# A change to a kernel

A Trainium2 kernel in raw Bass. Each change is traced through the code before it is run; then its result is given, and at the end why.

## The inputs

From the reference program:

~~~python
D_MODEL = 1024
BATCH = 1
SEQ = 512
DEPTH = 2
DEC_BATCH = 8
DEC_SEQ = 4
PAST_LEN = 256
PAGE_SIZE = 128
N_MIXERS = 2
CONV_EXPAND = 2
D_CONV = CONV_EXPAND * D_MODEL
CONV_WIDTH = 31
CONV_STATE = CONV_WIDTH - 1
N_HEADS = 16
HEAD_DIM = D_MODEL // N_HEADS
N_KV_GROUPS = 4
HEADS_PER_GROUP = N_HEADS // N_KV_GROUPS
D_ATTN = N_HEADS * HEAD_DIM
D_KV = N_KV_GROUPS * HEAD_DIM
CMP_BLOCK = 32
CMP_STRIDE = 16
CMP_HIDDEN = 2 * HEAD_DIM
SEL_BLOCK = 64
N_SELECT = 16
WINDOW = 512
N_BRANCH = 3
N_KV_SLOTS = 6
N_PAGED_SLOTS = 4
Q_BLOCK = 64
NSA_IN = 2 * D_ATTN + N_KV_SLOTS * D_KV + N_BRANCH * N_HEADS
N_CONV_LAYERS = (DEPTH + 1) // 2
N_NSA_LAYERS = DEPTH // 2
NORM_EPS = 1e-6
FORCE_SCORE = 1e4
kernel_name = "conformer_conv_nsa_hybrid_step"
_drawn_inputs = setup_inputs
def setup_inputs(seed: int = 0) -> dict:
    key = jax.random.key(seed)
    ks = jax.random.split(key, 24)
    nrm = lambda k, shape, sc: jax.random.normal(k, shape, jnp.float32) * sc
    n_pages = PAST_LEN // PAGE_SIZE
    n_used = DEC_BATCH * n_pages
    n_pool = (5 * n_used + 3) // 4
    perm = jax.random.permutation(ks[0], n_pool)
    page_table = perm[:n_used].reshape(DEC_BATCH, n_pages).astype(jnp.int32)
    win_keep = min(WINDOW, PAST_LEN)
    return {
        "x_prompt": nrm(ks[1], (BATCH, SEQ, D_MODEL), 1.0),
        "x_sample": nrm(ks[2], (DEC_BATCH, DEC_SEQ, D_MODEL), 1.0),
        "cache_kv": nrm(ks[3], (N_NSA_LAYERS, n_pool, PAGE_SIZE, N_PAGED_SLOTS, N_KV_GROUPS, HEAD_DIM), 1.0),
        "state_kv_win": nrm(ks[4], (N_NSA_LAYERS, DEC_BATCH, win_keep, 2, N_KV_GROUPS, HEAD_DIM), 1.0),
        "state_conv": nrm(ks[5], (N_CONV_LAYERS, DEC_BATCH, CONV_STATE, D_CONV), 0.5),
        "page_table": page_table,
        "norm_g": 1.0 + nrm(ks[6], (DEPTH, D_MODEL), 0.02),
        "final_norm_g": 1.0 + nrm(ks[7], (D_MODEL,), 0.02),
        "conv_w_in": nrm(ks[8], (N_CONV_LAYERS, D_MODEL, 3 * D_CONV), D_MODEL ** -0.5),
        "conv_dw_w": nrm(ks[9], (N_CONV_LAYERS, CONV_WIDTH, D_CONV), CONV_WIDTH ** -0.5),
        "conv_dw_b": nrm(ks[10], (N_CONV_LAYERS, D_CONV), 0.02),
        "conv_ln_g": 1.0 + nrm(ks[11], (N_CONV_LAYERS, D_CONV), 0.02),
        "conv_ln_b": nrm(ks[12], (N_CONV_LAYERS, D_CONV), 0.02),
        "conv_w_out": nrm(ks[13], (N_CONV_LAYERS, D_CONV, D_MODEL), D_CONV ** -0.5),
        "nsa_w_in": nrm(ks[14], (N_NSA_LAYERS, D_MODEL, NSA_IN), D_MODEL ** -0.5),
        "nsa_w_out": nrm(ks[15], (N_NSA_LAYERS, D_ATTN, D_MODEL), D_ATTN ** -0.5),
        "nsa_cmp_pe": nrm(ks[16], (N_NSA_LAYERS, 2, CMP_BLOCK, HEAD_DIM), 0.1),
        "nsa_cmp_w1": nrm(ks[17], (N_NSA_LAYERS, 2, CMP_BLOCK, HEAD_DIM, CMP_HIDDEN), (CMP_BLOCK * HEAD_DIM) ** -0.5),
        "nsa_cmp_w2": nrm(ks[18], (N_NSA_LAYERS, 2, CMP_HIDDEN, HEAD_DIM), CMP_HIDDEN ** -0.5),
    }
def setup_inputs(seed=0):
    import zlib
    import numpy as np
    out = dict(_drawn_inputs(seed))
    spreads = {}
    factors = {'final_norm_g': 2.865,
     'conv_dw_b': 3.995,
     'conv_ln_g': 7.023,
     'conv_ln_b': 8.0,
     'nsa_cmp_pe': 3.658}
    for name, (base, spread) in spreads.items():
        noise = np.random.default_rng([zlib.crc32(name.encode()), seed]).standard_normal(out[name].shape)
        drawn = base * np.exp(spread * noise) if base else spread * noise
        out[name] = jnp.asarray(drawn.astype(out[name].dtype))
    for name, factor in factors.items():
        out[name] = (out[name] * factor).astype(out[name].dtype)
    return out
~~~

## The kernel

This version passes the check below. Parts that the changes do not touch are left out, as marked.

~~~python
import numpy as np
import concourse.bass as bass
from concourse import mybir
from contextlib import ExitStack
F32 = mybir.dt.float32
F32R = mybir.dt.float32r
I32 = mybir.dt.int32
ACT = mybir.ActivationFunctionType
ALU = mybir.AluOpType
AX = mybir.AxisListType
P = 128
D = 1024
KT = D // P
NP_, NS_ = 512, 32
T = NP_ + NS_
# ... lines 16 to 46 left out
VTOK = 2 * GROUPS * HD + GL
VH = VTOK // 2
# ... lines 49 to 56 left out
SAMPLE_WIN = 8
# ... lines 58 to 62 left out
def sample_unit(v):
    w, br = divmod(v, 2) if v < SAMPLE_WIN else (v - SAMPLE_WIN, 2)
    return w // 2, w % 2, br
def build(nc, io):
    ctx = ExitStack()
    with ctx:
        def at(name, shape, offset, dt=F32):
            return nc.alloc_sbuf_tensor_at(name, shape, dt, offset=offset)
        def sem(name):
            return ctx.enter_context(nc.semaphore(name))
        ROW = T * 4
        o = BASE
        X = at("X", [P, KT, T], o); o += KT * ROW
        SM = o; o += 12288
        HR = o; o += KT * ROW
        W1R = o; o += 16384
        G0 = o; o += 2 * KT * ROW
        G1 = o
        NR = 229344 - 4 * ROW
# ... lines 82 to 84 left out
        gains = at("gains", [P, 3, KT], s); s += 96
# ... lines 86 to 93 left out
        rstd4 = at("rstd4", [P, Q], NR + ROW)
        sq = at("sq", [P, 2, T], NR + 2 * ROW)
        Hh = at("Hh", [P, KT, T], HR, F32R)
        Xl = at("Xl", [P, KT, T], BASE, F32R)
        ringAh = at("ringAh", [P, 3, KT, P], W1R, F32R)
        diag = at("diag", [P, 2, PTAPS // NSH, NCG, 32], W1R + 3 * KT * P * 4)
        diag_last = at("diag_last", [P, PTAPS_LAST // NSH, NCG, 32], W1R)
        C = at("C", [P, CT, T], G0)
        s = G1
        Z1 = at("Z1", [P, CT, T], s); s += CT * ROW
# ... lines 104 to 108 left out
        sig = at("sig", [P, 2, T], s); s += 2 * ROW
        acc = at("acc", [P, NP_], s); s += NP_ * 4
        prod = at("prod", [P, 32, NS_], s); s += 32 * NS_ * 4
        mid = [at("mid0", [P, NP_], NR + 2 * ROW), at("mid1", [P, NP_], NR + 2 * ROW + NP_ * 4),
               at("mid2", [P, NP_], W1R + 3 * KT * P * 4 + NP_ * 4)]
# ... lines 114 to 117 left out
        Ch = at("Ch", [P, CT, T], G1, F32R)
# ... lines 119 to 122 left out
        ringCh = [at(f"ringCh{i}", [P, CT, P], o, F32R) for i, o in enumerate((HR, W1R, W1R + CT * P * 4))]
# ... lines 124 to 131 left out
        WTOK = s
        wtok = at("wtok", [P, KT, VTOK], s)
# ... lines 134 to 139 left out
        S = at("S", [P, 4, NP_], s); s += 4 * NP_ * 4
        assert s <= NR - 2048
        cache_cmp = at("cache_cmp", [P, 2, SEQS * GROUPS, P], G1)
        cache_sel = at("cache_sel", [P, SEQS, NPG, 4 * P], G1)
        s = RINGA - 2048
        KTm = at("KTm", [P, 2, 2, T], s); s += 4 * ROW
# ... lines 146 to 152 left out
        Hl = at("Hl", [P, KT, T], G0 + KT * ROW, F32R)
        Hlz = at("Hlz", [P, KT, T], G1, F32R)
        ringEl = at("ringEl", [P, 3, KT, P], VSR, F32R)
        ringEh = [at("ringEh0", [P, KT, P], BIAS, F32R), at("ringEh1", [P, KT, P], PTR, F32R)]
        wtokl = at("wtokl", [P, KT, VTOK], WTOK, F32R)
        wtokh = at("wtokh", [P, KT - 1, VTOK], G0, F32R)
        wtokh_last = at("wtokh_last", [P, VTOK], 217728, F32R)
        RS = at("RS", [P, T], SMT + 2 * P * 4)
# ... lines 161 to 166 stand in the diff
        KS = [at("KS0", [P, GROUPS, NP_], W1R + 4 * NP_ * 4, F32R), at("KS1", [P, GROUPS, NP_], VSR, F32R)]
        KL = [at("KL0", [P, 2, 2, T], RINGA - 2048, F32R), at("KL1", [P, 2, 2, NP_], G1 + 6 * NPG * 4 * P * 4, F32R)]
        QS = [[at("QS00", [P, NP_], NR - 2048, F32R), at("QS01", [P, NP_], PTR + NP_ * 4, F32R)],
              [at("QS10", [P, NP_], SMT + 2 * P * 4, F32R), at("QS11", [P, NP_], NR + 4 * (NKEY + P) * 4, F32R)]]
        PTA = at("PTA", [P, 2, 2, 2, 2, P], HR)
        PTB = at("PTB", [P, 2, 4, 2, P], HR + 8 * 2 * P * 4)
        cache_win = at("cache_win", [P, SEQS, 8 * P], HR)
        s = NR
# ... lines 175 to 208 left out
        def halves(i):
            return ((ps[:, 2 * i, 0:TA], slice(0, TA)), (ps[:, 2 * i + 1, 0:TB], slice(TA, T)))
# ... lines 211 to 272 left out
        w1_in = sem("w1_in")
        small_in = sem("small_in")
        pages_in = sem("pages_in")
        cmp_in = sem("cmp_in")
        sel_in = sem("sel_in")
        win_in = sem("win_in")
        cbias_in = sem("cbias_in")
        sbias_in = sem("sbias_in")
        wE_in = [sem(f"wE_in{i}") for i in range(3)]
# ... lines 282 to 295 stand in the diff
        v_kept = sem("v_kept")
        grow_done = sem("grow_done")
        grow_kept = sem("grow_kept")
        zeros_set = sem("zeros_set")
        kk_stored = sem("kk_stored")
        k_stored = sem("k_stored")
        grow_ready = sem("grow_ready")
        gates_ready = sem("gates_ready")
        cmpm_ready = sem("cmpm_ready")
# ... lines 305 to 339 left out
        pv_done = sem("pv_done")
# ... lines 341 to 344 left out
        ss_t = sem("ss_t")
        ss_pt = sem("ss_pt")
        ss_pv = sem("ss_pv")
        os_kept = sem("os_kept")
        os_t = sem("os_t")
        og_sample = sem("og_sample")
        og = sem("og")
# ... lines 352 to 357 left out
        y_ready = sem("y_ready")
        k_first = (4, 5, 0, 1, 2, 3, 6, 7)
        def f_pair(n):
            return (n + 1) % 4
        def first_of(i):
            return min(i * P, T - P)
        def tok_bank(i):
            return 2 * f_pair(i)
        def weights_at(u):
# ... lines 367 to 372 stand in the diff
        @block.sync
        def _(sp):
            for i in range(4):
                sp.dma_start(X[:, 2 * i:2 * i + 2], io["x"][:, 2 * i:2 * i + 2]).then_inc(x_in[i], 16)
            sp.dma_start(gains[:], io["gains"]).then_inc(gains_in, 16)
            def load_wA(c, par, turn):
                if turn is not None:
                    sp.wait_ge(z_done, c - 1)
                sp.dma_start(ringA[:, par], io["w_a"][c]).then_inc(wA_in[par], 16)
# ... lines 382 to 414 left out
            for n in range(KT):
# ... lines 416 to 420 left out
                if n == 2:
                    sp.dma_start(X[:], io["x"]).then_inc(x_again, 16)
# ... lines 423 to 432 left out
            sp.dma_start(wtok[:], io["w_t"]).then_inc(wtok_in, 16)
# ... lines 434 to 460 left out
            sp.dma_start(w_o(4), io["w_o"][4]).then_inc(wO_in[4], 16)
# ... lines 462 to 470 left out
            for n in range(4):
                sp.dma_start(w_o(n), io["w_o"][n]).then_inc(wO_in[n], 16)
            sp.wait_ge(pc_set, 8)
            sp.dma_start(w_o(5), io["w_o"][5]).then_inc(wO_in[5], 16)
# ... lines 475 to 477 left out
            for n in range(6, KT):
                sp.dma_start(w_o(n), io["w_o"][n]).then_inc(wO_in[n], 16)
            sp.wait_ge(pv_done, 32)
            sp.dma_start(cache_win[:], io["cache_win"]).then_inc(win_in, 16)
            for k in range(KT):
                sp.wait_ge(y_ready, k + 1)
                sp.dma_start(io["y"][:, k], X[:, k]).then_inc(stored, 16)
# ... lines 485 to 487 left out
        def _(pe):
# ... lines 489 to 513 left out
            def split_product(dst_of, wh, wl, xh, xl, first, last):
                for w, x, begins, ends in ((wh, xh, first, False), (wh, xl, False, False), (wl, xh, False, last)):
                    for dst, cols in dst_of:
                        mm = nc.tensor.matmul(dst, w, x[:, cols], start=begins, stop=ends)
                return mm
            def project(c, par, j, pair, done):
                pe.wait_ge(wAl_ready, 3 * c + j + 1)
                for k in range(KT):
                    mm = split_product(halves(pair), ringAh[:, j, k, :], ringAl[:, par, j, k, :],
                                       Hh[:, k, :], Xl[:, k, :], k == 0, k == KT - 1)
# ... lines 524 to 528 left out
            def add_taps(c, diags):
# ... lines 530 to 533 left out
                for q, d in enumerate(diags):
# ... lines 535 to 549 left out
            def first_tile():
                for k in range(KT):
                    pe.wait_ge(h1h_ready, k + 1)
                    pe.wait_ge(h1l_ready, k + 1)
                    for j in range(2):
                        if k == 0:
                            pe.wait_ge(wAl_ready, j + 1)
                        mm = split_product(halves(j), ringAh[:, j, k, :], ringAl[:, 0, j, k, :],
                                           Hh[:, k, :], Xl[:, k, :], k == 0, k == KT - 1)
# ... lines 559 to 580 left out
            def out1(n, k):
                return split_product(halves(1 + (n + 1) % 3), ringCh[n % 3][:, k, :], ringCl[:, n % 3, k, :],
# ... lines 583 to 606 left out
            def f_part(n, k, pair, low):
                return split_product(halves(pair), ringEh[n % 2][:, k, :], ringEl[:, n % 3, k, :],
                                     Hh[:, k, :], low[:, k, :], k == 0, k == KT - 1)
            def f_tile(n, pair, low=Hl):
                pe.wait_ge(wEh_ready, n + 1)
                pe.wait_ge(wEl_ready, n - 1)
                for k in range(KT):
                    mm = f_part(n, k, pair, low)
                mm.then_inc(f_done, 1)
# ... lines 616 to 622 stand in the diff
                    for part, w in enumerate((ringEh[n][:, k, :], ringEl[:, n, k, :])):
                        for dst, cols in halves(f_pair(n)):
                            nc.tensor.matmul(dst, w, Hh[:, k, cols], start=(i == part == 0),
                                             stop=False)
                if i in (3, 5):
# ... lines 628 to 634 stand in the diff
                if n == 0:
                    pe.wait_ge(rstd_kept, 3)
                    pe.wait_ge(x_added, KT)
                    for j, bank in enumerate((6, 7, 0, 1)):
                        mm = nc.tensor.matmul(ps[:, bank, 0:Q], ones[32 * j:32 * j + 1, :], rstd4[32 * j:32 * j + 1, :],
                                              start=True, stop=True)
                    mm.then_inc(rstd_ready, 1)
            pe.wait_ge(rs_ready, 2)
            for i in range(5):
                mm = nc.tensor.matmul(ps[:, 0, i:i + 1], RS[0:1, first_of(i):first_of(i) + P], ones[0:1, 0:1],
                                      start=True, stop=True)
            mm.then_inc(rstd_ready, 1)
            for n in range(2, FT_KV):
                if n == 3:
                    pe.wait_ge(rs_ready, 3)
# ... lines 650 to 657 stand in the diff
                else:
                    pe.wait_ge(v_kept, 1)
                first = first_of(i)
                for k in range(KT):
                    wh = wtokh[:, k, :] if k < KT - 1 else wtokh_last[:]
                    dst_of = [(ps[:, tok_bank(i) + b, 0:VH], slice(b * VH, (b + 1) * VH)) for b in range(2)]
                    mm = split_product(dst_of, Hh[:, k, first:first + P], Hl[:, k, first:first + P],
                                       wh, wtokl[:, k, :], k == 0, k == KT - 1)
# ... lines 666 to 779 left out
            def pv(i, m, half):
                gp, b, late = i // 4, m // 2, m % 2
                bank = 6 + i % 2
                if m == half == 0:
# ... lines 784 to 786 left out
                    if i >= 2:
                        pe.wait_ge(og, i - 1)
# ... lines 789 to 820 left out
            def sample_scores(v):
# ... lines 822 to 826 left out
                if v == SAMPLE_WIN:
# ... lines 828 to 840 left out
            def sample_transpose(v):
# ... lines 842 to 849 left out
                mm.then_inc(ss_t, 1)
            def sample_pv(v):
                gp, sg, br = sample_unit(v)
                m = v // 2 if v < SAMPLE_WIN else v - 4
# ... lines 854 to 859 left out
                if m >= 6:
                    pe.wait_ge(og_sample, m - 5)
                if br == 0:
                    nc.tensor.matmul(out[:, 0:P], PT[:, v % 2, 0:P], vcs[:, gp * P:(gp + 1) * P],
                                     start=True, stop=False).then_inc(ss_pv, 1)
# ... lines 865 to 873 left out
                nc.tensor.matmul(out[:, 0:P], PT[0:NS_, v % 2, PAST:PAST + P], V[0:NS_, 4, vnew:vnew + P],
                                 start=False, stop=True).then_inc(ss_pv, 1)
# ... lines 876 to 878 left out
            def out2(n, ks, dst_of):
                for k in ks:
                    for dst, cols in dst_of:
                        mm = nc.tensor.matmul(dst, w_o(n)[:, k, :], ZT[:, k, cols], start=(k == 0), stop=(k == KT - 1))
                return mm
            for v in range(16):
# ... lines 885 to 891 left out
                if v - 4 >= SAMPLE_WIN:
                    sample_turn(v - 4 - SAMPLE_WIN)
                if v == 0:
                    pe.wait_ge(og, 8)
                if quarter == 0:
                    pe.wait_ge(wO_in[n], 16)
                    if n >= 2:
                        pe.wait_ge(x2_added, n - 1)
                mm = out2(n, range(2 * quarter, 2 * quarter + 2), [(ps[:, 6 + n % 2], slice(0, NP_))])
                if quarter == 3:
                    mm.then_inc(out2_done, 1)
            def sample_rows():
                pe.wait_ge(x2_added, 3)
                for half in range(2):
                    for j in range(4):
                        kt = 4 * half + j
                        mm = nc.tensor.matmul(ps[32 * j:32 * j + 32, 6, :], ZT[:, kt, NP_:T], WOq[:, :, kt, :],
                                              start=(half == 0), stop=(half == 1))
                mm.then_inc(rows_done, 1)
            def fold_rows():
                pe.wait_ge(tables_set, 3)
                pe.wait_ge(rows_kept, 1)
                for m in range(4):
                    mm = nc.tensor.matmul(ps[:, 6, NS_ * m:NS_ * m + NS_], OS[:, m], fold[:], start=True, stop=True)
                mm.then_inc(out2s_done, 1)
# ... lines 917 to 929 stand in the diff
                    elif n == 6:
                        sample_rows()
                        pe.wait_ge(os_kept, 8)
                    else:
# ... lines 934 to 940 stand in the diff
            pe.wait_ge(rstd_kept, 4)
            pe.wait_ge(x2_added, KT)
            spread(2, rstd4).then_inc(rstd_ready, 1)
        @block.scalar
        def _(act):
            for k in range(KT):
                act.wait_ge(x_in[k // 2], 16)
                if k >= 2:
                    act.wait_ge(sq_summed, k - 1)
                nc.scalar.activation(sq[:, k % 2, :], X[:, k, :], ACT.Square).then_inc(squared, 1)
# ... lines 951 to 956 left out
            def high_wA(par, j):
                nc.scalar.activation(ringAh[:, j], ringA[:, par, j], ACT.Copy).then_inc(wAh_ready, 1)
# ... lines 959 to 961 left out
            for k in range(KT):
                act.wait_ge(h_ready, k + 1)
                nc.scalar.activation(Hh[:, k, :], X[:, k, :], ACT.Copy).then_inc(h1h_ready, 1)
            act.wait_ge(consts_in, 48)
            def tile(c, par, next_turn):
# ... lines 967 to 987 left out
                nc.scalar.activation(ps[:, 7], VP[:, par, 0:NP_], ACT.Identity, scale=tapc[:, par, 0:1],
                                     bias=tapc[:, par, TAPS:TAPS + 1]).then_inc(near_set, 1)
                if next_turn is not None:
# ... lines 991 to 993 left out
                    for j in range(MTAPS):
                        tap = ATAPS + j
                        nc.scalar.activation(mid[j][:], VP[:, par, tap:tap + NP_], ACT.Copy,
                                             scale=tapc[:, par, tap:tap + 1]).then_inc(mid_set, 1)
                nc.scalar.activation(ctail[:, c, :], VP[:, par, NP_:NP_ + STATE], ACT.Copy).then_inc(tail_kept, 1)
# ... lines 999 to 1010 left out
            for n in range(2):
# ... lines 1012 to 1014 left out
                nc.scalar.activation(ringCh[n][:], ringC[:, n], ACT.Copy).then_inc(wCh_ready, 1)
# ... lines 1016 to 1023 left out
            def high_wC(n):
# ... lines 1025 to 1029 left out
                nc.scalar.activation(ringCh[n % 3][:], ringC[:, n % 3], ACT.Copy).then_inc(wCh_ready, 1)
            for c in range(CT + 2):
                if c < CT:
                    act.wait_ge(scaled, c + 1)
                    nc.scalar.activation(C[:, c, :], C[:, c, :], ACT.Silu, scale=lng[:, c:c + 1],
                                         bias=lnb[:, c:c + 1]).then_inc(activated, 1)
                if c >= 2:
                    act.wait_ge(c_gated, c - 1)
                    nc.scalar.activation(Ch[:, c - 2, :], C[:, c - 2, :], ACT.Copy).then_inc(ch_ready, 1)
            def square_x(k):
                act.wait_ge(x_added, k + 1)
                act.wait_ge(sq_summed, KT + CT + k - 1)
                nc.scalar.activation(sq[:, k % 2, :], X[:, k, :], ACT.Square).then_inc(squared, 1)
            def high_wE(n):
                if n >= FT:
                    return
                act.wait_ge(wE_in[n % 3], 16 * (n // 3 + 1))
                if n >= 2:
                    act.wait_ge(f_done, n - 1)
                nc.scalar.activation(ringEh[n % 2][:], ringE[:, n % 3], ACT.Copy).then_inc(wEh_ready, 1)
            for n in range(3, KT):
                high_wC(n)
                square_x(n - 3)
            act.wait_ge(out1_done, 6)
# ... lines 1054 to 1060 stand in the diff
            square_x(KT - 2)
            for k in k_first[2:7]:
                high_h(k)
            square_x(KT - 1)
            high_h(k_first[7])
            root(3)
            act.wait_ge(store_p, 16)
            act.wait_ge(rstd_ready, 3)
            for b in range(2):
                nc.scalar.activation(RS[:, 2 * Q * b:2 * Q * b + 2 * Q].rearrange("p (b q) -> p b q", b=2),
                                     ps[:, 6 - 6 * b:8 - 6 * b, 0:Q], ACT.Copy).then_inc(rs_ready, 1)
# ... lines 1072 to 1078 stand in the diff
                rows = slice(0, P) if i < 4 else slice(P - NS_, P)
                act.wait_ge(tok_done, i + 1)
                nc.scalar.activation(V[0:rows.stop - rows.start, i, :].rearrange("p (b n) -> p b n", b=2),
                                     ps[rows, tok_bank(i):tok_bank(i) + 2, 0:VH], ACT.Copy,
                                     scale=rcol[rows, i:i + 1]).then_inc(v_kept, 1)
            act.wait_ge(v_kept, 5)
            logits = V[:, 0:4, 2 * GROUPS * HD:VTOK].rearrange("p t (h b) -> p t h b", b=3)
            nc.scalar.activation(gates_c[:], logits[:, :, :, 0], ACT.Sigmoid)
            nc.scalar.activation(gates_sw[:].rearrange("p t (h b) -> p t h b", b=2), logits[:, :, :, 1:3],
# ... lines 1088 to 1101 left out
            def z_tile(i):
                act.wait_ge(z_scaled, i + 1)
                nc.scalar.activation(ZT[:, i, :], ZT[:, i, :], ACT.Silu).then_inc(zt_ready, 1)
            def keep_compressed(t):
                act.wait_ge(cs_t, t + 1)
                nc.scalar.activation(PCT[:, :, P * t:P * t + P].rearrange("p (a j) q -> p a j q", a=2),
                                     ps[0:HD, 6:8, :].rearrange("p a (j q) -> p a j q", j=4), ACT.Copy).then_inc(cs_kept, 1)
# ... lines 1109 to 1118 left out
            def exp(i, u):
# ... lines 1120 to 1122 left out
                nc.scalar.activation(w, w, ACT.Exp, scale=-1.0, bias=nmax[:, u:u + 1],
                                     accum_out=rsum[:, u:u + 1]).then_inc(exp_ready, 1)
            def copy_weights(i, u):
# ... lines 1126 to 1134 left out
                nc.scalar.activation(dst, ps[:, 4 + u % 2, 0:(t + 1) * P].rearrange("p (k q) -> p k q", q=P),
                                     ACT.Copy).then_inc(pt_kept, 1)
# ... lines 1137 to 1141 left out
                        copy_weights(i - 1, u + 11)
                    exp(i, u)
            attend(0)
            with act.Fori(1, 8) as i:
                attend(i)
            for u in range(11, 16):
                copy_weights(7, u)
            def square_out(i, n):
# ... lines 1150 to 1161 stand in the diff
                    nc.scalar.activation(OS[:].rearrange("p w q -> p (w q)"), ps[:, 6], ACT.Copy).then_inc(rows_kept, 1)
                act.wait_ge(x2_added, n + 1)
                square_out(i, n)
            act.wait_ge(x2s_added, 1)
            for n in range(4):
                square_out(3 + n, n)
            act.wait_ge(x2_added, KT)
            square_out(KT - 1, KT - 1)
            root(4)
        @block.vector
        def _(dve):
# ... lines 1173 to 1175 left out
            def inverse_variance(n, bank, count, done, cols=Q):
                dve.wait_ge(sq_summed, done)
                nc.vector.tensor_scalar(rstd4[:, 0:cols], ps[:, bank, 0:cols], 1.0 / count, EPS,
                                        ALU.mult, ALU.add).then_inc(mean_sq, 1)
                dve.wait_ge(mean_sq, n)
                nc.vector.reciprocal(rstd4[:, 0:cols], rstd4[:, 0:cols]).then_inc(inv_var, 1)
            def normalized(dst, src, gain, factor):
                return nc.vector.scalar_tensor_tensor(quarters(dst), quarters(src), gain, factor, ALU.mult, ALU.mult)
            def low_h1(k):
                dve.wait_ge(h1h_ready, k + 1)
                nc.vector.tensor_tensor(Xl[:, k, :], X[:, k, :], Hh[:, k, :].bitcast(F32), ALU.subtract).then_inc(h1l_ready, 1)
# ... lines 1187 to 1189 left out
            for k in range(KT):
                x2 = X[:, k, :].rearrange("p (b t) -> p b t", b=2)
                nc.vector.scalar_tensor_tensor(x2, x2, gains[:, 0, k:k + 1], ps[:, 6:8, 0:2 * Q],
                                               ALU.mult, ALU.mult).then_inc(h_ready, 1)
# ... lines 1194 to 1198 left out
            def near_tap(c, par, k, last):
# ... lines 1200 to 1204 left out
                nc.vector.scalar_tensor_tensor(acc[:] if k == last else ps[:, 7], src, w, ps[:, 7],
                                               ALU.mult, ALU.add).then_inc(near_step, 1)
            def far_tap(c, par, j):
# ... lines 1208 to 1210 left out
                nc.vector.scalar_tensor_tensor(dst, VP[:, par, k:k + NP_], tapc[:, par, k:k + 1], ps[:, 6],
                                               ALU.mult, ALU.add).then_inc(kept_step, 1)
            def tile(c, par, ntaps=ATAPS):
# ... lines 1214 to 1220 left out
                nc.vector.tensor_tensor(VP[:, par, STATE:].rearrange("p (b t) -> p b t", b=2), prompt_of(1),
                                        sig[:, par, 0:NP_].rearrange("p (b t) -> p b t", b=2),
                                        ALU.mult).then_inc(v_ready, 1)
                nc.vector.tensor_tensor(VS[:, c, :, STATE:], sample_of(1).rearrange("p (s t) -> p s t", s=SEQS),
                                        sig[:, par, NP_:T].rearrange("p (s t) -> p s t", s=SEQS),
                                        ALU.mult).then_inc(v_ready, 1)
# ... lines 1227 to 1250 left out
            nc.vector.tensor_scalar(mean4[:], ps[:, 0, 0:Q], 1.0 / DC, None, ALU.mult).then_inc(mean_ready, 1)
            dve.wait_ge(mean_ready, 2)
            dve.wait_ge(pool_step, 7 * CT)
            for c in range(CT):
                nc.vector.tensor_tensor(quarters(C[:, c, :]), quarters(C[:, c, :]), ps[:, 4:8, 0:Q],
                                        ALU.subtract).then_inc(centered, 1)
# ... lines 1257 to 1259 left out
            def scale(c):
                nc.vector.tensor_tensor(quarters(C[:, c, :]), quarters(C[:, c, :]), ps[:, 0:4, 0:Q],
                                        ALU.mult).then_inc(scaled, 1)
            for c in range(CT + 4):
                if c < CT:
                    scale(c)
                if c >= 4:
                    dve.wait_ge(ch_ready, c - 3)
                    nc.vector.tensor_tensor(Cl[:, c - 4, :], C[:, c - 4, :], Ch[:, c - 4, :].bitcast(F32),
                                            ALU.subtract).then_inc(cl_ready, 1)
            def low_wC(n):
                dve.wait_ge(wCh_ready, n + 1)
                nc.vector.tensor_tensor(ringCl[:, n % 3], ringC[:, n % 3], ringCh[n % 3][:].bitcast(F32),
                                        ALU.subtract).then_inc(wCl_ready, 1)
            for n in range(KT):
# ... lines 1275 to 1279 left out
                nc.vector.tensor_tensor(X[:, n, 0:NP_].rearrange("p (b t) -> p b t", b=2), prompt_of(1 + (n + 1) % 3),
                                        X[:, n, 0:NP_].rearrange("p (b t) -> p b t", b=2), ALU.add)
                nc.vector.tensor_tensor(X[:, n, NP_:T], sample_of(1 + (n + 1) % 3), X[:, n, NP_:T],
                                        ALU.add).then_inc(x_added, 1)
            dve.wait_ge(x_added, KT)
            def low_wE(n):
                if n >= FT:
                    return
                dve.wait_ge(wEh_ready, n + 1)
# ... lines 1289 to 1297 stand in the diff
                    inverse_variance(3, 0, D, 2 * KT + CT)
            dve.wait_ge(rstd_ready, 4)
# ... lines 1300 to 1308 stand in the diff
                pair = f_pair(n)
                if n < 4:
                    kv, gp = divmod(n, 2)
                    for r in range(2):
                        rows = slice(HD * r, HD * r + HD)
                        for par in range(2):
                            nc.vector.tensor_tensor(split(KK[HD * par:HD * par + HD, kv, 2 * gp + r, :]),
                                                    ps[rows, 2 * pair:2 * pair + 2, par:TA:2], RSp[rows, :, par::2], ALU.mult)
                    nc.vector.tensor_tensor(KN[:, n, :], sample_of(pair), RS[:, NP_:T], ALU.mult).then_inc(kv_kept, 1)
                else:
                    b, gp = divmod(n - 4, 2)
                    nc.vector.tensor_tensor(split(KTm[:, b, gp, 0:NP_]), prompt_of(pair), RSp, ALU.mult)
                    nc.vector.tensor_tensor(KTm[:, b, gp, NP_:T], sample_of(pair), RS[:, NP_:T], ALU.mult).then_inc(kv_kept, 1)
# ... lines 1322 to 1335 left out
            for sg in range(2):
                nc.vector.tensor_tensor(gtmp[:, sg], ps[:, 2 + sg:3 + sg, 0:GL].to_broadcast([P, 2, GL]), headsel[:],
                                        ALU.mult).then_inc(grow_kept, 1)
            dve.wait_ge(grow_kept, 2)
            nc.vector.tensor_reduce(grow[:].rearrange("p a g b -> p (a g) b"),
                                    gtmp[:].rearrange("p a g (h b) -> p (a g) b h", b=3), AX.X, ALU.add).then_inc(grow_kept, 1)
# ... lines 1342 to 1344 left out
            def keep_q(i):
                pair = 3 if i % 2 else 1
                dve.wait_ge(f_done, FT_KV + i + 1)
                nc.vector.scalar_tensor_tensor(split(QT[:, i, 0:NP_]), prompt_of(pair), HD ** -0.5, RSp, ALU.mult, ALU.mult)
                nc.vector.scalar_tensor_tensor(QT[:, i, NP_:T], sample_of(pair), HD ** -0.5, RS[:, NP_:T],
                                               ALU.mult, ALU.mult).then_inc(q_kept, 1)
            def scale_z(i):
                dve.wait_ge(f_done, FT_KV + FT_Q + i + 1)
                nc.vector.tensor_tensor(split(ZT[:, i, 0:NP_]), prompt_of(i % 2), RSp, ALU.mult)
                nc.vector.tensor_tensor(ZT[:, i, NP_:T], sample_of(i % 2), RS[:, NP_:T], ALU.mult).then_inc(z_scaled, 1)
# ... lines 1355 to 1383 left out
            for t in range(4):
# ... lines 1385 to 1393 left out
                nc.vector.tensor_reduce(m16[:], Sh, AX.X, ALU.max).then_inc(cs_step, 1)
# ... lines 1395 to 1397 left out
                nc.vector.tensor_tensor(Sh, Sh, m16[:].unsqueeze(2).to_broadcast([P, HEADS, 32]),
                                        ALU.subtract).then_inc(cs_step, 1)
# ... lines 1400 to 1402 left out
                nc.vector.tensor_reduce(s16[:], Sh, AX.X, ALU.add).then_inc(cs_step, 1)
# ... lines 1404 to 1408 left out
                nc.vector.tensor_tensor(s16[:], s16[:], gates_c[:, t, :], ALU.mult).then_inc(cs_step, 1)
                dve.wait_ge(cs_step, 9 * t + 8)
                nc.vector.tensor_tensor(Sh, Sh, s16[:].unsqueeze(2).to_broadcast([P, HEADS, 32]),
                                        ALU.mult).then_inc(cs_step, 1)
# ... lines 1413 to 1422 left out
            for r in (1, 0):
# ... lines 1424 to 1427 left out
                for half in (1, 0):
                    nc.vector.tensor_tensor(KL[r][HD * half:HD * half + HD, 1, 0, 0:NP_], KTm[rows, 1, 0, 0:NP_],
                                            KS[1][rows, r, :].bitcast(F32), ALU.subtract).then_inc(kl1_ready, 1)
# ... lines 1431 to 1442 left out
            def normalize(i, u):
# ... lines 1444 to 1448 left out
                nc.vector.tensor_scalar(w, w, gsc[:, u:u + 1], gpair[:, t, r, b:b + 1],
                                        ALU.mult, ALU.mult).then_inc(p_ready, 1)
# ... lines 1451 to 1454 left out
            def gate_heads(i, par):
                dve.wait_ge(pv_done, 4 * i + 4)
                nc.vector.tensor_tensor(ZT[:, i, 0:NP_], ps[:, 6 + par], ZT[:, i, 0:NP_], ALU.mult).then_inc(og, 1)
# ... lines 1458 to 1478 left out
            nc.vector.tensor_reduce(fold[:], ident[:].rearrange("p (j c) -> p c j", j=4), AX.X, ALU.add).then_inc(tables_set, 1)
# ... lines 1480 to 1482 left out
            def sample_softmax_in(v):
# ... lines 1484 to 1486 left out
                if v >= 4:
                    dve.wait_ge(ss_t, v - 3)
                nc.vector.tensor_tensor_reduce(S[:, v % 4, 0:n], ps[:, v % 2, 0:n], sbias[:, gp, sg, at_:at_ + n], -1.0, 3e38,
                                               ALU.add, ALU.min, nmax[:, v:v + 1]).then_inc(ss_ready, 1)
            def sample_softmax_out(v):
# ... lines 1492 to 1496 left out
                nc.vector.tensor_tensor(m16[:, v:v + 1], s16[:, v:v + 1], grow[:, sg, gp, br:br + 1], ALU.mult).then_inc(ss_step, 1)
                dve.wait_ge(ss_step, 3 * v + 2)
                nc.vector.tensor_scalar(S[:, v % 4, 0:n], S[:, v % 4, 0:n], m16[:, v:v + 1], None, ALU.mult).then_inc(ss_step, 1)
            def sample_copy(v):
                dve.wait_ge(ss_t, v + 1)
                if v >= 2:
                    dve.wait_ge(ss_pv, v - 1)
# ... lines 1504 to 1508 left out
            def sample_keep(m):
                w = m % 4
                dve.wait_ge(ss_pv, 2 * m + 2 if m < 4 else m + 5)
# ... lines 1512 to 1516 left out
            def sample_gate(w):
                gp, sg = divmod(w, 2)
                dve.wait_ge(os_t, w + 1)
                for r in range(2):
                    rows = slice(HD * r, HD * r + HD)
                    o4 = ps[rows, 4 + w % 2, P:2 * P].rearrange("p (s r j t) -> p r j s t", s=4, r=2, j=HPG)
                    zt = ZT[rows, HPG * gp:HPG * gp + HPG, NP_ + 16 * sg:NP_ + 16 * sg + 16]
                    zt = zt.rearrange("p j (s t) -> p j s t", s=4)
                    op = nc.vector.tensor_tensor(zt, o4[:, r], zt, ALU.mult)
                op.then_inc(og_sample, 1)
            def add_out(n):
                dve.wait_ge(out2_done, n + 1)
                if n < 4:
                    nc.vector.tensor_tensor(X[:, n, 0:NP_], ps[:, 6 + n % 2], X[:, n, 0:NP_], ALU.add).then_inc(x2_added, 1)
                else:
                    pair = (n - 4) % 3
                    nc.vector.tensor_tensor(split(X[:, n, 0:NP_]), prompt_of(pair), split(X[:, n, 0:NP_]), ALU.add)
                    nc.vector.tensor_tensor(X[:, n, NP_:T], sample_of(pair), X[:, n, NP_:T], ALU.add).then_inc(x2_added, 1)
            for v in range(2 * KT):
# ... lines 1536 to 1538 left out
                    sample_softmax_out(v - 1)
                if 2 <= v < 14:
                    sample_copy(v - 2)
                if 3 <= v < 15:
                    if v - 3 >= SAMPLE_WIN:
                        sample_keep(v - 3 - 4)
                    elif (v - 3) % 2:
                        sample_keep((v - 3) // 2)
                if v - 4 >= SAMPLE_WIN:
# ... lines 1548 to 1553 stand in the diff
            nc.vector.tensor_tensor(X[:, 0:4, NP_:T], ps[:, 6, 0:4 * NS_].rearrange("p (k t) -> p k t", k=4),
                                    X[:, 0:4, NP_:T], ALU.add).then_inc(x2s_added, 1)
            add_out(KT - 1)
            inverse_variance(4, 7, D, 3 * KT + CT)
            dve.wait_ge(rstd_ready, 5)
            dve.wait_ge(x2_added, KT)
            for k in range(KT):
                normalized(X[:, k, :], X[:, k, :], gains[:, 2, k:k + 1], ps[:, 2:6, 0:Q]).then_inc(y_ready, 1)
        @block.gpsimd
        def _(pool):
            def tile(c, par):
# ... lines 1565 to 1568 left out
                for s0 in range(STEPS):
# ... lines 1570 to 1572 left out
                    op = nc.gpsimd.tensor_tensor(dst, win, w, ALU.mult)
                op.then_inc(pool_step, 1)
                nc.gpsimd.tensor_tensor(prod[:, TAPS, :], ones[:, 0:NS_],
                                        tapc[:, par, TAPS:TAPS + 1].to_broadcast([P, NS_]), ALU.mult).then_inc(pool_step, 1)
                for i, n in enumerate((16, 8, 4, 2)):
# ... lines 1578 to 1583 left out
            def diagonals(c, par, ptaps=PTAPS):
# ... lines 1585 to 1591 left out
                nc.gpsimd.tensor_tensor(dst, istack[:].unsqueeze(1).unsqueeze(1).to_broadcast([P, n, NCG, 32]),
                                        w.to_broadcast([P, n, NCG, 32]), ALU.mult).then_inc(diag_ready, 1)
            def low_wA(c, par, j):
                pool.wait_ge(wAh_ready, 3 * c + j + 1)
                nc.gpsimd.tensor_tensor(ringAl[:, par, j], ringA[:, par, j], ringAh[:, j].bitcast(F32),
                                        ALU.subtract).then_inc(wAl_ready, 1)
# ... lines 1598 to 1623 left out
            for n in range(3):
# ... lines 1625 to 1629 left out
                nc.gpsimd.tensor_tensor(ringCl[:, n], ringC[:, n], ringCh[n][:].bitcast(F32),
                                        ALU.subtract).then_inc(wCl_first, 1)
            for c in range(CT):
                pool.wait_ge(activated, c + 1)
                nc.gpsimd.tensor_tensor(C[:, c, :], C[:, c, :], Z1[:, c, :], ALU.mult).then_inc(c_gated, 1)
            for n in range(2):
                pool.wait_ge(wEh_ready, n + 1)
                nc.gpsimd.tensor_tensor(ringEl[:, n], ringE[:, n], ringEh[n][:].bitcast(F32),
                                        ALU.subtract).then_inc(wEl_first, 1)
# ... lines 1639 to 1655 left out
            for i, (r, half) in enumerate(((0, 0), (0, 1), (1, 0), (1, 1))):
# ... lines 1657 to 1659 left out
            for i, (r, half) in enumerate(((1, 1), (1, 0), (0, 1), (0, 0))):
                rows = slice(HD * r, HD * r + HD)
                nc.gpsimd.tensor_tensor(KL[r][HD * half:HD * half + HD, 0, :, 0:NP_], KTm[rows, 0, :, 0:NP_],
                                        KS[0][rows, r::2, :].bitcast(F32), ALU.subtract).then_inc(kl_ready, 1)
# ... lines 1664 to 1667 left out
            def sharpen(i):
                pool.wait_ge(cs_done, 4)
                pool.wait_ge(tables_set, 2)
                nc.gpsimd.tensor_tensor(QT[:, i, 0:NP_], QT[:, i, 0:NP_], steep[:, i:i + 1].to_broadcast([P, NP_]),
                                        ALU.mult).then_inc(q_sharp, 1)
                pool.wait_ge(q_sharp, i + 1)
            def query(i, par, r):
# ... lines 1675 to 1684 left out
                nc.gpsimd.tensor_tensor(ptick[other, r:r + 1], ones[other, 0:1], ones[other, 0:1], ALU.mult)
                nc.gpsimd.tensor_tensor(q[other, :], QT[rows, i, 0:NP_], q[rows, :].bitcast(F32),
                                        ALU.subtract).then_inc(ql_set, 1)
# ... lines 1688 to 1702 left out
            def last_low_keys():
                pool.wait_ge(kh1_ready, 4)
                for i, (r, half) in enumerate(((1, 1), (1, 0), (0, 1), (0, 0))):
                    rows = slice(HD * r, HD * r + HD)
                    nc.gpsimd.tensor_tensor(KL[r][HD * half:HD * half + HD, 1, 1, 0:NP_], KTm[rows, 1, 1, 0:NP_],
                                            KS[1][rows, 2 + r, :].bitcast(F32), ALU.subtract).then_inc(kl1_last, 1)
                    pool.wait_ge(kl1_last, i + 1)
            for i in range(8):
# ... lines 1711 to 1716 stand in the diff
def by_partition(v, n):
    return np.ascontiguousarray(v.reshape(n, P).T)
def shape_constants():
    out = {}
    slope = np.exp2(-8.0 * np.arange(1, HEADS + 1) / HEADS).astype(np.float32)
    by_step = np.array([[slope[8 * (i // 4) + 4 * r + i % 4] for r in range(2)] for i in range(8)], np.float32)
    out["slopes"] = np.ascontiguousarray(np.broadcast_to(by_step, (P, 8, 2)))
    q, k = np.arange(P)[:, None], np.arange(NP_)[None, :] - (NP_ - P)
# ... lines 1725 to 1750 left out
def kernel(x_prompt, x_sample, cache_kv, state_kv_win, state_conv, page_table, norm_g, final_norm_g,
# ... lines 1752 to 1755 left out
    A = np.asarray
# ... lines 1757 to 1759 left out
    arrays["gains"] = np.ascontiguousarray(g.reshape(3, KT, P).transpose(2, 0, 1))
# ... lines 1761 to 1780 left out
    w_o = by_pairs(A(nsa_w_out)[0].T, HD).T
    arrays["w_o"] = np.ascontiguousarray(w_o.reshape(KT, P, KT, P).transpose(2, 1, 0, 3))
# ... lines 1783 to 1827 left out
~~~

## The check

Each version is built for the chip and then run in the instruction-level simulator with its race detector on. The run must end, and the outputs must be finite and agree with the reference within bounds. A version can fail by a data race, a semaphore race, a deadlock, NaN or inf, wrong values, a read of memory that it has not written, or a refusal by the build. The simulator fills memory that was never written with NaN and refuses most reads of bytes that still belong to an earlier tile.

## Change 1, to the kernel above

~~~diff
--- before.py
+++ after.py
@@ -161,6 +161,11 @@
         QT = at("QT", [P, 8, T], G0)
         ZT = at("ZT", [P, 8, T], G0 + KT * ROW)
         WOq = at("WOq", [P, 4, KT, P], G0)
+        WOh = at("WOh", [P, 4, KT, P], W1R, F32R)
+        WOpl = at("WOpl", [P, KT, P], WTOK, F32R)
+        Zh = at("Zh", [P, KT, T], G1, F32R)
+        Zl = at("Zl", [P, KT - 1, T], G1 + KT * ROW, F32R)
+        Zl_last = at("Zl_last", [P, T], WTOK + KT * P * 4 + 6 * ROW, F32R)
         W1 = at("W1", [P, 2, CBLK // 2, P], W1R)
         cbias = at("cbias", [P, 4, NP_], W1R)
         SX = at("SX", [P, 4, NP_], W1R)
@@ -282,14 +287,14 @@
         wO_in = [sem(f"wO_in{i}") for i in range(KT)]
         rs_ready = sem("rs_ready")
         z_scaled = sem("z_scaled")
-        hh_ready = sem("hh_ready")
-        hl_ready = sem("hl_ready")
+        high_ready = sem("high_ready")
+        low_ready = sem("low_ready")
         hl_moved = sem("hl_moved")
         wEh_ready = sem("wEh_ready")
         wEl_first = sem("wEl_first")
         wEl_ready = sem("wEl_ready")
-        wTh_ready = sem("wTh_ready")
-        wTl_ready = sem("wTl_ready")
+        w_high_ready = sem("w_high_ready")
+        w_low_ready = sem("w_low_ready")
         f_done = sem("f_done")
         kv_kept = sem("kv_kept")
         tok_done = sem("tok_done")
@@ -367,6 +372,10 @@
             return S[:, u % 8] if u % 8 < 4 else SX[:, u % 8 - 4]
         def w_o(n):
             return WOq[:, n] if n < 4 else WOp[:] if n == 5 else ringE[:, 2 if n == 4 else n - 6]
+        def w_low(n):
+            return WOpl[:] if n == 5 else ringEl[:, 2 if n == 4 else n - 6]
+        def z_low(k):
+            return Zl[:, k, :] if k < KT - 1 else Zl_last[:]
         def split(ap):
             return ap.rearrange("p (b t) -> p b t", b=2)
         block = ctx.enter_context(nc.Block())
@@ -616,7 +625,7 @@
             pe.wait_ge(wEh_ready, 2)
             pe.wait_ge(wEl_first, 2)
             for i, k in enumerate(k_first):
-                pe.wait_ge(hh_ready, i + 1)
+                pe.wait_ge(high_ready, i + 1)
                 for n in range(2):
                     if i == 0:
                         pe.wait_ge(x_added, 6 + n)
@@ -628,7 +637,7 @@
                     sum_x(KT - 2 if i == 3 else KT - 1)
             for n in range(2):
                 for i, k in enumerate(k_first):
-                    pe.wait_ge(hl_ready, i + 1)
+                    pe.wait_ge(low_ready, i + 1)
                     for dst, cols in halves(f_pair(n)):
                         mm = nc.tensor.matmul(dst, ringEh[n][:, k, :], Hl[:, k, cols], start=False, stop=(i == KT - 1))
                 mm.then_inc(f_done, 1)
@@ -650,8 +659,8 @@
                 if n >= 4:
                     pe.wait_ge(kv_kept, n - 3)
                 f_tile(n, f_pair(n))
-            pe.wait_ge(wTh_ready, KT)
-            pe.wait_ge(wTl_ready, KT)
+            pe.wait_ge(w_high_ready, KT)
+            pe.wait_ge(w_low_ready, KT)
             for i in range(5):
                 if i < 4:
                     pe.wait_ge(kv_kept, 5 + i)
@@ -917,13 +926,21 @@
             def sum_out(i):
                 pe.wait_ge(squared, 2 * KT + CT + i + 1)
                 add_up(7, sq2[:, i % 6], i == 0, i == KT - 1).then_inc(sq_summed, 1)
+            def out2_split(n, dst_of):
+                for k in range(KT):
+                    if n == 4:
+                        pe.wait_ge(high_ready, KT + k + 1)
+                        pe.wait_ge(low_ready, KT + k + 1)
+                    mm = split_product(dst_of, WOh[:, n - 4, k, :], w_low(n)[:, k, :], Zh[:, k, :], z_low(k),
+                                       k == 0, k == KT - 1)
+                return mm
             pe.wait_ge(ss_ready, 12)
             for n in range(4, KT):
-                pe.wait_ge(wO_in[n], 16)
+                pe.wait_ge(w_low_ready, KT + n - 3)
                 if n == 4:
-                    out2(n, range(KT), halves(0)[:1])
-                    pe.wait_ge(og_sample, 4)
-                    mm = out2(n, range(KT), halves(0)[1:])
+                    out2_split(n, halves(0)[:1])
+                    pe.wait_ge(low_ready, 2 * KT + 1)
+                    mm = out2_split(n, halves(0)[1:])
                 else:
                     if n == 5:
                         pe.wait_ge(ss_pt, 12)
@@ -934,7 +951,7 @@
                         fold_rows()
                         sum_out(0)
                         sum_out(1)
-                    mm = out2(n, range(KT), halves((n - 4) % 3))
+                    mm = out2_split(n, halves((n - 4) % 3))
                 mm.then_inc(out2_done, 1)
             for i in range(2, KT):
                 sum_out(i)
@@ -1054,7 +1071,7 @@
             for n in range(2):
                 high_wE(n)
             def high_h(k):
-                nc.scalar.activation(Hh[:, k, :], X[:, k, :], ACT.Copy, scale=gains[:, 1, k:k + 1]).then_inc(hh_ready, 1)
+                nc.scalar.activation(Hh[:, k, :], X[:, k, :], ACT.Copy, scale=gains[:, 1, k:k + 1]).then_inc(high_ready, 1)
             square_x(KT - 3)
             for k in k_first[:2]:
                 high_h(k)
@@ -1072,7 +1089,7 @@
             act.wait_ge(wtok_in, 16)
             for k in range(KT):
                 wh = wtokh[:, k, :] if k < KT - 1 else wtokh_last[:]
-                nc.scalar.activation(wh, wtok[:, k, :], ACT.Copy).then_inc(wTh_ready, 1)
+                nc.scalar.activation(wh, wtok[:, k, :], ACT.Copy).then_inc(w_high_ready, 1)
                 high_wE(k + 2)
             act.wait_ge(rs_ready, 3)
             for i in range(5):
@@ -1150,12 +1167,28 @@
                 if i >= 6:
                     act.wait_ge(sq_summed, 2 * KT + CT + i - 5)
                 nc.scalar.activation(sq2[:, i % 6], X[:, n, :], ACT.Square).then_inc(squared, 1)
+            def high_wO(n):
+                act.wait_ge(wO_in[n], 16)
+                nc.scalar.activation(WOh[:, n - 4], w_o(n), ACT.Copy).then_inc(w_high_ready, 1)
+            def high_z(k):
+                nc.scalar.activation(Zh[:, k, 0:NP_], ZT[:, k, 0:NP_], ACT.Copy).then_inc(high_ready, 1)
             act.wait_ge(pc_set, 8)
+            act.wait_ge(og, 8)
             for v in range(12):
                 n = NKEY if sample_unit(v)[2] else P
                 act.wait_ge(ss_ready, v + 1)
                 nc.scalar.activation(S[:, v % 4, 0:n], S[:, v % 4, 0:n], ACT.Exp, scale=-1.0, bias=nmax[:, v:v + 1],
                                      accum_out=rsum[:, v:v + 1]).then_inc(ss_exp, 1)
+                if v in (1, 3, 5, 7):
+                    high_wO(4 + v // 2)
+                if v == 10:
+                    act.wait_ge(ss_pv, SAMPLE_WIN)
+                    high_z(0)
+                    high_z(1)
+            for k in range(2, KT):
+                high_z(k)
+            act.wait_ge(og_sample, 4)
+            nc.scalar.activation(Zh[:, :, NP_:T], ZT[:, :, NP_:T], ACT.Copy).then_inc(high_ready, 1)
             for i, n in enumerate((4, 5, 6)):
                 if n == 5:
                     act.wait_ge(rows_done, 1)
@@ -1289,9 +1322,9 @@
                 nc.vector.tensor_tensor(ringEl[:, n % 3], ringE[:, n % 3], ringEh[n % 2][:].bitcast(F32),
                                         ALU.subtract).then_inc(wEl_ready, 1)
             def low_h(k):
-                dve.wait_ge(hh_ready, k_first.index(k) + 1)
+                dve.wait_ge(high_ready, k_first.index(k) + 1)
                 nc.vector.scalar_tensor_tensor(Hl[:, k, :], X[:, k, :], gains[:, 1, k:k + 1], Hh[:, k, :].bitcast(F32),
-                                               ALU.mult, ALU.subtract).then_inc(hl_ready, 1)
+                                               ALU.mult, ALU.subtract).then_inc(low_ready, 1)
             for i, k in enumerate(k_first):
                 low_h(k)
                 if i == 5:
@@ -1300,9 +1333,9 @@
             nc.vector.tensor_copy(rcol[:], ps[:, 0, 0:5]).then_inc(rs_ready, 1)
             RSp = RS[:, 0:NP_].rearrange("p (b t) -> p b t", b=2)
             for n in range(FT_KV):
-                dve.wait_ge(wTh_ready, n + 1)
+                dve.wait_ge(w_high_ready, n + 1)
                 wh = wtokh[:, n, :] if n < KT - 1 else wtokh_last[:]
-                nc.vector.tensor_tensor(wtokl[:, n, :], wtok[:, n, :], wh.bitcast(F32), ALU.subtract).then_inc(wTl_ready, 1)
+                nc.vector.tensor_tensor(wtokl[:, n, :], wtok[:, n, :], wh.bitcast(F32), ALU.subtract).then_inc(w_low_ready, 1)
                 if n < FT_KV - 1:
                     low_wE(n + 2)
                 dve.wait_ge(f_done, n + 1)
@@ -1548,6 +1581,11 @@
                     sample_gate(v - 4 - SAMPLE_WIN)
                 if v >= 5 and v % 4 == 1:
                     add_out(v // 4 - 1)
+            dve.wait_ge(high_ready, 2 * KT + 1)
+            dve.wait_ge(low_ready, 2 * KT)
+            nc.vector.tensor_tensor(Zl[:, :, NP_:T], ZT[:, 0:KT - 1, NP_:T], Zh[:, 0:KT - 1, NP_:T].bitcast(F32), ALU.subtract)
+            nc.vector.tensor_tensor(Zl_last[:, NP_:T], ZT[:, KT - 1, NP_:T], Zh[:, KT - 1, NP_:T].bitcast(F32),
+                                    ALU.subtract).then_inc(low_ready, 1)
             for n in range(3, 7):
                 add_out(n)
             dve.wait_ge(out2s_done, 1)
@@ -1711,6 +1749,15 @@
                 step(i, i % 2)
                 if i == 1:
                     last_low_keys()
+            for n in range(4, KT):
+                pool.wait_ge(w_high_ready, KT + n - 3)
+                nc.gpsimd.tensor_tensor(w_low(n), w_o(n), WOh[:, n - 4].bitcast(F32), ALU.subtract).then_inc(w_low_ready, 1)
+            for k in range(KT):
+                pool.wait_ge(high_ready, KT + k + 1)
+                if k == KT - 1:
+                    pool.wait_ge(ss_t, 12)
+                nc.gpsimd.tensor_tensor(z_low(k)[:, 0:NP_], ZT[:, k, 0:NP_], Zh[:, k, 0:NP_].bitcast(F32),
+                                        ALU.subtract).then_inc(low_ready, 1)
 def feature_major(xp, xs):
     x = np.concatenate([xp.reshape(NP_, D), xs.reshape(NS_, D)], axis=0)
     return np.ascontiguousarray(x.T.reshape(KT, P, T).transpose(1, 0, 2))
~~~

### Trace

1. Diff in order.
   - New names: WOh at W1R, WOpl at WTOK, Zh at G1, Zl at G1 + KT\*ROW, Zl_last at WTOK + 4096 + 6\*ROW.
   - hh_ready becomes high_ready, hl_ready becomes low_ready, wTh_ready becomes w_high_ready and wTl_ready becomes w_low_ready, in PE, ACT and DVE.
   - New helpers `w_low` and `z_low`.
   - PE: `out2_split` replaces `out2` for tiles 4 to 7. Its waits are w_low_ready, high_ready and low_ready; the PSUM pairs are unchanged.
   - ACT: `act.wait_ge(og, 8)`, `high_wO` at v = 1, 3, 5, 7, `high_z`, and a sample-column copy into Zh.
   - DVE: two subtracts into the sample columns of Zl and Zl_last.
   - Pool: four weight subtracts, then eight activation subtracts.

2. Semaphore totals.
   - high_ready: 8 increments from `high_h`, 8 from `high_z`, one from the sample copy, so 17. PE waits for 9 to 16, Pool for 9 to 16, DVE for 17.
   - low_ready: 8 from DVE `low_h`, 8 from Pool, then 1 from DVE, so 17. The last DVE increment follows `dve.wait_ge(low_ready, 2 * KT)`, so the Pool and DVE increments cannot swap. Pool's first needs high_ready 9, long after the h phase.
   - w_high_ready: 8, then 4 at values 9 to 12. Pool waits for KT + n - 3 = 9 for n = 4 and 12 for n = 7.
   - w_low_ready: 8 from DVE, then 4 from Pool. PE waits for 9 to 12. The reused counts agree.

3. Deadlock question at v = 10: ACT waits `ss_pv` ≥ 8. `sample_keep` waits for 2\*m+2 when m < 4 and for m+5 after that, so each unit gives one increment and 8 means units 0 to 7. Unit 7 needs exp 7, already issued on ACT. Nothing for unit 7 needs exp 11. PE's wait for low_ready 17 on its second pass over n = 4 needs og_sample 4 and the DVE subtracts, which need no tile 4 result. `add_out(3)` comes after those subtracts, and its tile does not gate them. No cycle shows.

4. Operands. Each Pool instruction reads SBUF only, and the Trainium skill's PSUM page bars only PSUM from it. Float32r destinations and bitcast reads have the form of `ringEl`. In the DVE subtract, `Zl[:, :, NP_:T]` is [P, 7, 32], and both sources are `0:KT - 1`, also 7. `split_product` gets wh, w_low, Zh and z_low slices of P by cols. Shapes match.

5. Bytes at G1. ROW = 544\*4 = 2176. Zh covers G1 to G1 + 17408, and Zl runs on 7\*2176 = 15232 to G1 + 32640. The old tenant cache_sel is [P, 8, 2, 512], 32768 bytes, so Zh and Zl lie on it. Its readers are branch 1 units with v < SAMPLE_WIN. Does the wait cover them? `act.wait_ge(ss_pv, SAMPLE_WIN)` comes after all eight value products, and Pool's Zl writes wait on high_ready 9, raised behind it. KL1 at G1 + 24576 is read by the prompt scores, which precede og 8. That closes it for printed readers.

6. Bytes at WTOK. Zl_last waits `ss_t` 12, which is set after the last sample transpose has read S. `sample_softmax_out` writes to S precede those transposes. WOpl is written by Pool after its turn of `step`. The layout between WTOK and S is left out, so no more can be said of WOpl.

7. Bytes at W1R. `HR = o; o += KT * ROW` gives W1R = HR + 17408, and `W1R = o; o += 16384` gives the region's size. WOh is [P, 4, 8, 128] of 4 bytes, 16384 bytes, so slots 0 to 3 start at HR + 17408, 21504, 25600 and 29696. What else lies there at that time? `cache_win = at("cache_win", [P, SEQS, 8 * P], HR)`. SEQS is 8: 32 sample tokens in sequences of DEC_SEQ = 4. Each sequence takes 1024\*4 = 4096 bytes, matching 256 window tokens of 2\*4\*64 floats over 128 partitions. The tensor covers HR to HR + 32768, which is W1R + 15360. The two overlap in 15360 bytes: most of sequence 4 and all of 5, 6 and 7.

8. Lifetimes. SP writes cache_win after `sp.wait_ge(pv_done, 32)`, signalled by win_in. It is the input of the window units v = 8 to 11, since `sample_unit` gives br = 2 there, and units 9 and 11 have sg = 1, the second group of sequences. ACT writes WOh[:, 0] after exp 1, WOh[:, 1] after exp 3, WOh[:, 2] after exp 5 and WOh[:, 3] after exp 7, all before exp 8.

9. Could something order these ACT writes against the DMA? `high_wO(4)` waits for wO_in[4] ≥ 16; that weight load is issued much earlier than cache_win. The ACT loop waits for pc_set 8, og 8, ss_ready 2 and w_o data. og 8 follows pv_done 32, the same event that releases the DMA, so it orders neither after the other. No printed ACT line waits win_in. `if v == SAMPLE_WIN:` on PE opens a left-out body at v = 8, too late for the ACT writes of v = 1 to 7. `high_wO(5)` at v = 3 and `high_wO(6)` at v = 5 have the same gap. So a DMA write and an ACT write meet in the same bytes with nothing between them. The Trainium skill's DMA page makes the completion semaphore the only order that an author has here.

10. If the DMA landed first, ACT would still replace window keys and values of sequences 4 to 7 before units 9 and 11 used them. If it landed last, tiles 4 to 7 would multiply by cache data. Both put wrong bytes under a reader, so no schedule is sound; a wait hidden on another engine for v ≤ 1 would at best turn the race into a refused read.

11. Weighing. Counts, shapes and G1 reuse close. The W1R overlap does not: cache_win and WOh are both live from the first sample units to the window units. The race detector meets the unordered DMA and ACT writes before outputs are compared, so the forecast is a data race, with a refused read as the second choice.

Verdict before the run: it fails with a data race (chance of passing: 4 in 100).

### Result

The version failed with a data race.

~~~text
RaceCondition: Single-core race (core 0)
WRITE(WOh_120) without proper synchronization with prior op WRITE(cache_win_138) that updates win_in to 16, but this WRITE only waited on win_in >= 0. The prior op is SDMA packets on HWDGE queue of SP (qSPDynamicHW) engines 0,1,2,3,4,5,6,7,8,9,10,11,12,13,14,15 (#202 on engine 0).
Prior Instruction I-893 :  SP DMACopy wait:S[pv_done]>=32 out=[dt.float32@cache_win_138_set:[[8192, 128], [1, 8192]]] in=[dt.float32@in_cache_win_set:[[8192, 128], [1, 8192]]] queue=qSPDynamicHW mode=Copy oob_is_err=True cce_op=AluOpType.bypass single_packet=False ant_dge_precooked=True  update:S[win_in]+=16
Current Instruction I-9052 : ACT Activation wait:S[wO_in4]>=16 out=[dt.float32r@WOh_120_set:[[4096, 128], [1, 1024]]] in=[dt.float32@ringE_89_set+2048:[[3072, 128], [1, 1024]], 0, 1, 0] func=ActivationFunctionType.Copy  update:S[w_high_ready]++1
~~~

## Trying a fix

Steps 7 to 9 found this fault. I-893 is SP's load of cache_win, released by pv_done 32. I-9052 is high_wO(4), whose only printed wait is wO_in4 at 16. The race detector therefore credits WOh's write with win_in >= 0.

~~~diff
--- before.py
+++ after.py
@@ -1180,10 +1180,11 @@
                 nc.scalar.activation(S[:, v % 4, 0:n], S[:, v % 4, 0:n], ACT.Exp, scale=-1.0, bias=nmax[:, v:v + 1],
                                      accum_out=rsum[:, v:v + 1]).then_inc(ss_exp, 1)
-                if v in (1, 3, 5, 7):
-                    high_wO(4 + v // 2)
                 if v == 10:
                     act.wait_ge(ss_pv, SAMPLE_WIN)
                     high_z(0)
                     high_z(1)
+            act.wait_ge(ss_pv, 12)
+            for n in range(4, KT):
+                high_wO(n)
             for k in range(2, KT):
                 high_z(k)
~~~

At ss_pv 12 every window product has finished, so WOh may replace cache_win. PE issues those products and the output transposes before its w_low_ready wait, and none needs WOh, so no cycle appears. Counts and their order stay the same, and Pool's low weights only move later. The remaining risk is a left-out tenant, such as sq2 or OS, in W1R, WTOK or G1. A pass is likely. Chance of passing: 77 in 100.

The patched version passed the check.

The run confirms the forecast: no race, no cycle and correct outputs (the patched version was not run on a chip). The patch cures the fault, for `WOh` is written only after the last window unit's product. It moves the four high weight copies from between the sample exponentials, which run on the same engine, to after the last of them. By the printed lines that wait and the copies could also stand after the `high_z` loop, which needs neither; that order was not run. The risk named for W1R, WTOK and G1 was a guess at left-out lines. The calls of `sample_pv` on PE stand on left-out lines too; the run, which did not deadlock, shows that they come before the `w_low_ready` wait.

## Why change 1 failed

A wait for `win_in` alone would order the two writes, yet destroy keys and values still needed; the write has to follow the last reader. That a later access is ordered after a DMA's write through that DMA's completion semaphore is the rule of the Trainium skill's DMA page; the overlap is from the code. Before the change no printed write to a tensor whose base is printed fell in W1R while the window cache was live. By that overlap a chip would be harmed too (not run).

The trace in hindsight. The forecast was right. Steps 7 to 9 decided it, and they hold: the 15360-byte overlap, then no wait for the cache load before the ACT copies. Steps 5 and 6 rested partly on left-out readers and on the left-out layout above WTOK, and step 9 on left-out lines that might have held a wait for `win_in`. The patched version keeps Zh, Zl, Zl_last and WOpl at the same places, which settles the doubts of steps 5 and 6 for the simulator only, and only with the writes of WOpl and of the prompt columns of Zl, Zl_last and tiles 2 to 7 of Zh moved behind `ss_pv` 12. The race message itself settles that of step 9.

To carry over. When a new buffer is aliased onto an old region, form the byte range of every tensor whose base lies below it too. Where an earlier tenant overlaps, find what orders the first new write after all of its readers; if a reader waited for the tenant's full load, the order after that reader covers the load as well.
